# A change to a kernel

A Trainium2 kernel in raw Bass. Each change is traced through the code before it is run; then its result is given, and at the end why.

## The inputs

From the reference program:

~~~python
D_MODEL = 1024
BATCH = 1
SEQ = 1024
DEPTH = 2
CHUNK = 64
N_EVEN = (DEPTH + 1) // 2
N_ODD = DEPTH // 2
A_HEADS = 8
A_KV_HEADS = 2
A_HEAD_DIM = 64
A_WINDOW = 128
A_WIN_CHUNKS = A_WINDOW // CHUNK
ROPE_THETA = 10000.0
B_HEADS = 4
B_HEAD_DIM = 128
B_CONV = 4
NORM_EPS = 1e-6
C_WIDTH = D_MODEL
C_HEADS = 4
C_BLOCK = C_WIDTH // C_HEADS
C_CONV = 4
C_EXP = 8.0
N_GROUPS = 4
EXPERTS_PER_GROUP = 8
N_EXPERTS = N_GROUPS * EXPERTS_PER_GROUP
TOP_K_INNER = 2
D_EXPERT = 512
MOE_BLOCK = 128
DN_ALPHA = (2.0 * DEPTH) ** 0.25
DN_BETA = (8.0 * DEPTH) ** -0.25
LN_EPS = 1e-5
A_Q = A_HEADS * A_HEAD_DIM
A_KV = A_KV_HEADS * A_HEAD_DIM
B_W = B_HEADS * B_HEAD_DIM
HYB_IN = A_Q + 2 * A_KV + 4 * B_W + 2 * B_HEADS
HYB_MIX = A_Q + B_W
HYB_SPLITS = [A_Q, A_Q + A_KV, A_Q + 2 * A_KV, A_Q + 2 * A_KV + 3 * B_W,
              A_Q + 2 * A_KV + 4 * B_W, A_Q + 2 * A_KV + 4 * B_W + B_HEADS]
kernel_name = "hybrid_swa_deltanet_rglru_hmoe"
F32 = jnp.float32
~~~

The reference program's inputs, by name, type and shape:

~~~text
x: float32 [1, 1024, 1024]
positions: int32 [1, 1024]
hyb_w_in: float32 [1, 1024, 2824]
hyb_sinks: float32 [1, 8]
hyb_conv_w: float32 [1, 4, 1536]
hyb_a_log: float32 [1, 4]
hyb_dt_bias: float32 [1, 4]
hyb_norm_g: float32 [1, 128]
hyb_w_out: float32 [1, 1024, 1024]
rec_w_in: float32 [1, 1024, 2048]
rec_conv_w: float32 [1, 4, 1024]
rec_conv_b: float32 [1, 1024]
rec_w_a: float32 [1, 4, 256, 256]
rec_b_a: float32 [1, 1024]
rec_w_x: float32 [1, 4, 256, 256]
rec_b_x: float32 [1, 1024]
rec_lambda: float32 [1, 1024]
rec_w_out: float32 [1, 1024, 1024]
moe_rg_w: float32 [2, 1024, 4]
moe_rg_b: float32 [2, 4]
moe_re_w: float32 [2, 1024, 32]
moe_re_b: float32 [2, 32]
moe_w_gate: float32 [2, 32, 1024, 512]
moe_w_up: float32 [2, 32, 1024, 512]
moe_w_down: float32 [2, 32, 512, 1024]
ln_g: float32 [2, 2, 1024]
ln_b: float32 [2, 2, 1024]
~~~

## The kernel

This version passes the check below. Parts that the changes do not touch are left out, as marked.

~~~python
from contextlib import ExitStack
import numpy as np
import concourse.bass as bass
from concourse import mybir
from concourse.alu_op_type import AluOpType as ALU
ACT = mybir.ActivationFunctionType
# ... lines 7 to 12 stand in the diff
D = 1024
NT = SEQ // P
KC = D // P
HALF = 512
# ... lines 17 to 23 left out
EXPERTS = GROUPS * PER_GROUP
# ... lines 25 to 38 left out
def ahead(n, kinds):
    return sum(kind in kinds for kind in KIND[:n])
C_ID, C_UTRI, C_USTRICT, C_ONES = 0, P, 2 * P, 3 * P
C_AMASK = 4 * P
# ... lines 43 to 49 stand in the diff
R_ROUTE = 16 + P
N_ROW = R_ROUTE + 2 * ROUTES
def constants():
    c = np.zeros((P, N_CONST), np.float32)
# ... lines 54 to 57 left out
    c[:, C_USTRICT:C_USTRICT + P] = i < j
    c[:, C_ONES:C_ONES + P] = 1.0
    c[:, C_AMASK:C_AMASK + P] = np.where((i < P // 2) & (j < P // 2), -1e30, 0.0)
    half = A_HD // 2
    c[:, C_IOTA:C_IOTA + P] = j
# ... lines 63 to 69 stand in the diff
class Steps:
    def __init__(self, eng, sem, base=0):
        self.eng, self.sem, self.base, self.n = eng, sem, base, 0
    def link(self, ins):
        self.n += 1
        ins.then_inc(self.sem, 1)
        self.eng.wait_ge(self.sem, self.base + self.n)
def program(nc, a, out):
    ctx = ExitStack()
    with ctx:
        def sb(name, shape, dt=F32, scope=ctx):
            return scope.enter_context(nc.sbuf_tensor(name, shape, dt))
        def sb_both(name, shape, scope=ctx):
            with ExitStack() as passing:
                plain = sb(name, shape, scope=passing)
            return plain, sb(name + "_r", shape, F32R, scope=scope)
        stage_sems = []
        def sem(name):
            stage_sems.append(nc.alloc_semaphore(name))
            return stage_sems[-1]
        def end_stage():
            nc.clear_and_free_semaphores(list(stage_sems))
            nc.all_engine_barrier()
            stage_sems.clear()
        h_dram = nc.dram_tensor("h_rows", (SEQ, D), F32, kind="Internal").ap()
# ... lines 95 to 100 stand in the diff
        gates = sb("gates", [P, 2, NT])
# ... lines 102 to 108 stand in the diff
        hybrid(m, w_first)
        end_stage()
        place = (nc.sbuf_usable_end - 4 * KC * SEQ) // 64 * 64 - 4 * 2 * KC * P
        w_ch = tuple(nc.alloc_sbuf_tensor_at(x, [P, 2, KC, P], dt, offset=place) for x, dt in (("rw_ch", F32), ("rw_ch_r", F32R)))
        for layer in range(2):
            y = (hT, None, hT_r, None)
            if layer == 1:
                place = (nc.sbuf_usable_end - 4 * KC * SEQ) // 64 * 64
                gate = nc.alloc_sbuf_tensor_at("gelu", [P, KC, SEQ], F32, offset=place)
                gate_r = nc.alloc_sbuf_tensor_at("gelu_r", [P, KC, SEQ], F32R, offset=place)
                recurrent(m, gate, gate_r, w_ch)
                y = (gate, hT_r, gate_r, gate)
            experts = ExitStack()
            with experts:
                raw = sb(f"raw{layer}", [P, EARLY, PIECE], scope=experts)
                landed = [sem(f"landed{layer}{slot}") for slot in range(RAW)]
                route = Route(m, layer, experts)
                mix_and_route(m, layer, raw, landed, y, route, (w_first, w_first_r) if layer == 0 else None)
# ... lines 127 to 135 stand in the diff
    def c(self, at, n=P):
        return self.cst[:, at:at + n]
def log1p_steps(v, steps, out, e, z, z2, poly):
# ... lines 139 to 148 left out
def hybrid(m, w_out):
    nc, a, sb, sem = m.nc, m.a, m.sb, m.sem
    at_dram = nc.dram_tensor("key_products", (NT, B_HEADS, P // SUB, SUB, SUB), F32, kind="Internal").ap()
    bt_dram = nc.dram_tensor("beta_rows", (NT * B_HEADS, P), F32, kind="Internal").ap()
    t_dram = nc.dram_tensor("inverses", (2, NT, B_HEADS, P // SUB, SUB, SUB), F32, kind="Internal").ap()
    scope = ExitStack()
# ... lines 155 to 177 left out
def project(m, qT, kT, v_tok, z, bkq, bkq_r, vb, vb_r, beta, g_raw):
    nc, a, sb, sem, ps, hT = m.nc, m.a, m.sb, m.sem, m.ps, m.hT
    scope = ExitStack()
    with scope:
# ... lines 182 to 186 left out
        ones = sb("ones", [P, P], F32R, scope=scope)
# ... lines 188 to 218 left out
        with nc.Block() as block:
            @block.sync
            def _(sp):
                sp.dma_start(w_vs[:], a["w_vs"]).then_inc(s_wv, 16)
                for q in range(4):
                    cols = slice(2 * q * P, 2 * (q + 1) * P)
                    sp.dma_start(hT[:, :, cols], a["xT"][:, :, cols]).then_inc(s_x[q], 16)
                for k in range(2):
                    sp.dma_start(w_z[:, 4 * k:4 * k + 4, :], a["w_z"][:, 4 * k:4 * k + 4, :]).then_inc(s_wz[k], 16)
                sp.dma_start(m.cst[:], a["cst"]).then_inc(s_in, 16)
                sp.dma_start(m.rows[:], a["rows"].partition_broadcast(P)).then_inc(s_in, 16)
# ... lines 230 to 302 left out
            def _(act):
# ... lines 304 to 309 left out
                for g in range(2 * NT):
                    t = g % NT
                    if g < NT and g % 2 == 0:
# ... lines 313 to 315 left out
                        for chunks, high in x_hi_parts:
                            act.activation(high[:, :, cols], hT[:, chunks, cols], ACT.Copy).then_inc(x_taken, 1)
# ... lines 318 to 338 left out
                act.activation(soft[:, 5, 0:4], m.rows[:, R_ALOG:R_ALOG + 4], ACT.Exp).then_inc(soft_out, 1)
                act.activation(ones[:], m.c(C_ONES), ACT.Copy).then_inc(ones_out, 1)
# ... lines 341 to 373 left out
            def _(v):
# ... lines 375 to 377 left out
                for q in range(4):
                    cols = slice(2 * q * P, 2 * (q + 1) * P)
                    v.wait_ge(proj, 2 * q + 2)
                    for k, (chunks, high) in enumerate(x_hi_parts):
                        v.wait_ge(x_taken, 2 * q + k + 1)
                        take_low(v, x_lo[:, chunks, cols], hT[:, chunks, cols], high[:, :, cols]).then_inc(x_split, 1)
# ... lines 384 to 429 left out
                def finish_tile(n):
# ... lines 431 to 435 left out
                    both = ps[:, 4 + 2 * (n % 2):6 + 2 * (n % 2), :]
# ... lines 437 to 447 left out
                    else:
                        v.tensor_tensor(vb[:, :, i, :], both.rearrange("p u (t f) -> p (u t) f", f=P),
                                        beta[:, :, i:i + 1].to_broadcast([P, NT, P]), ALU.mult).then_inc(fin, 1)
                for n in range(N_CH):
                    kind, i = ORDER[n]
                    if kind != "r":
# ... lines 454 to 458 left out
                        for k in range(1, CONV):
                            ins = v.scalar_tensor_tensor(acc, raw[:, n % 2, k:k + SEQ], conv_w[:, i, k:k + 1], acc,
# ... lines 461 to 463 left out
                        ins.then_inc(conv, 1)
# ... lines 465 to 472 left out
def attention(m, qT, kT, v_tok, inverse, joins):
    nc, sb, sem, ps, hT = m.nc, m.sb, m.sem, m.ps, m.hT
    scope = ExitStack()
    C = P // 2
    with scope:
# ... lines 478 to 483 left out
        s_dve, s_v, before = sem("att_dve"), sem("att_v_back"), sem("att_v_zero")
# ... lines 485 to 488 left out
        with nc.Block() as block:
# ... lines 490 to 509 left out
            def _(pe):
                def scores(t):
                    if t >= 2:
                        pe.wait_ge(expd, t - 1)
                    for i in range(4):
                        for g in range(A_KV):
                            b = 64 * g
                            for half in range(2):
# ... lines 518 to 523 left out
                                else:
                                    first = t * P - C + C * half
# ... lines 526 to 635 left out
SUB = 32
def delta_keys(m, bkq, kbg, kg, attnT, beta, g_raw, Gc, glast, at_dram, bt_dram, s_sys, joins, inverse):
    nc, sb, sem, ps = m.nc, m.sb, m.sem, m.ps
    scope = ExitStack()
    H = B_HEADS
    with scope:
# ... lines 642 to 649 left out
        gb, relu, gexp, diff, expd, masked, qg_out = (sem(f"dk_{x}") for x in
            ("gb", "relu", "gexp", "diff", "exp", "mask", "qg"))
        kk, k_turned, at_out, attn_out, keys_out = (sem(f"dk_{x}") for x in ("kk", "k_turned", "at", "attn", "keys"))
        bank = lambda b: ps[:, b, :].rearrange("p (h w) -> p h w", w=P)
        col = lambda x: x[:, :, None].to_broadcast([P, H, P])
        span = lambda t: slice(t * P, (t + 1) * P)
        with nc.Block() as block:
# ... lines 657 to 713 left out
            def _(pool):
# ... lines 715 to 717 left out
                for t in range(NT):
                    j = t % 2
                    pool.wait_ge(expd, t + 1)
                    pool.tensor_tensor(decay[:, j], decay[:, j], m.cst[:, None, C_UTRI:C_UTRI + P].to_broadcast([P, H, P]),
                                       ALU.mult).then_inc(masked, 1)
                    pool.wait_ge(gexp, t + 1)
                    pool.wait_ge(kk, t + 1)
                    pool.tensor_tensor(bkq[:, 1, :, span(t)], bkq[:, 1, :, span(t)], expg[:, j], ALU.mult).then_inc(qg_out, 1)
            @block.vector
            def _(v):
# ... lines 728 to 737 left out
                for t in range(NT):
# ... lines 739 to 747 left out
                    v.wait_ge(masked, t + 1)
                    both = ps[:, 4 * j + 1:4 * j + 3, :].rearrange("p b (h a w) -> p (b h) a w", a=2, w=P)
                    v.tensor_tensor(bkq[:, 0, :, span(t)], both[:, :, 0, :], decay[:, j], ALU.mult).then_inc(at_out, 1)
                    v.tensor_tensor(attnT[:, :, span(t)], both[:, :, 1, :], decay[:, j], ALU.mult).then_inc(attn_out, 1)
            @block.sync
            def _(sp):
                sp.wait_ge(bt_out, 1)
                sp.dma_start(bt_dram, bT[:]).then_inc(s_sys, 16)
                for t in range(NT):
                    sp.wait_ge(at_out, t + 1)
                    for b in range(P // SUB):
                        rows = slice(SUB * b, SUB * (b + 1))
                        cols = slice(t * P + SUB * b, t * P + SUB * (b + 1))
                        sp.dma_start(at_dram[t, :, b].rearrange("h j i -> j h i"), bkq[rows, 0, :, cols]).then_inc(s_sys, 16)
class Inverse:
    def __init__(self, m, scope, at_dram, bt_dram, t_dram, s_sys, s_inv):
        sb, sem = m.sb, m.sem
        self.m, self.at_dram, self.bt_dram, self.t_dram = m, at_dram, bt_dram, t_dram
        self.A = sb("iv_a", [P, SUB, SUB], scope=scope)
        self.T = sb("iv_t", [P, SUB, SUB], scope=scope)
        self.part = sb("iv_part", [P, SUB * SUB // 4], scope=scope)
        self.b = sb("iv_b", [P, SUB], scope=scope)
        self.written, self.stored = s_sys, s_inv
        self.loaded, self.cleared, self.ready, self.turned = (sem(f"iv_{x}") for x in ("in", "cleared", "ready", "turned"))
# ... lines 772 to 788 left out
    def eliminate(self, v, steps, j):
        rows, cols = SUB - 1 - j, j + 1
        part = self.part[:, 0:rows * cols].rearrange("p (r c) -> p r c", c=cols)
# ... lines 792 to 794 left out
        ins = v.tensor_tensor(below, below, part, ALU.subtract)
        if j < SUB - 2:
            steps.link(ins)
        else:
            ins.then_inc(self.ready, 1)
# ... lines 800 to 807 left out
class Joins:
    def __init__(self, m, space, bkq, t_dram, s_inv):
        self.T, self.TT, self.C5 = (space[:, n] for n in range(3))
        self.bkq, self.t_dram, self.s_inv = bkq, t_dram, s_inv
        self.zero = m.sem("dn_zero")
        self.s_t, self.s_c5 = ([m.sem(f"dn_{x}_in{j}") for j in range(2)] for x in ("t", "c5"))
    def load_blocks(self, sp, t):
        j = t % 2
        for b in range(P // SUB):
            rows, cols = slice(SUB * b, SUB * (b + 1)), slice(SUB * (b % 2), SUB * (b % 2 + 1))
            for k, x in enumerate((self.T, self.TT)):
                sp.dma_start(x[rows, j, :, cols], self.t_dram[k, t, :, b].rearrange("h i c -> i h c")).then_inc(self.s_t[j], 16)
    def load_near(self, sp, t):
        j = t % 2
        for b in range(0, P // SUB, 2):
            rows = slice(SUB * b, SUB * (b + 1))
            sp.dma_start(self.C5[rows, j, :, SUB:], self.bkq[rows, 0, :, t * P + SUB * (b + 1):t * P + SUB * (b + 2)]
                         ).then_inc(self.s_c5[j], 16)
def delta_net(m, z, bkq, vb, kbg, kg, attnT, beta, glast, joins, w_out):
    nc, sb, sem, ps, hT = m.nc, m.sb, m.sem, m.ps, m.hT
    scope = ExitStack()
    H = B_HEADS
    PAIRS = NT // 2
    with scope:
        def tile(name, k=2):
            return sb(name, [P, k, H, P], scope=scope)
        C = P // 2
# ... lines 835 to 839 left out
        part = lambda b, rows, hd: ps[rows, b, hd * C:(hd + 1) * C]
# ... lines 841 to 849 left out
        span = lambda t: slice(t * P, (t + 1) * P)
        XB, TB = (lambda t: 2 * (t % 2)), (lambda t: 2 * (t % 2) + 1)
# ... lines 852 to 862 left out
        with nc.Block() as block:
# ... lines 864 to 961 left out
            def _(v):
# ... lines 963 to 967 left out
                def scale(t, mm, rows, dst, done):
                    v.wait_ge(mm, t + 1)
                    by_row = beta[rows, t, :, None].to_broadcast([rows.stop - rows.start, H, C])
                    v.tensor_tensor(dst[rows, t % 2], parts(XB(t), rows), by_row, ALU.mult).then_inc(done, 1)
                def join_first(t):
# ... lines 973 to 975 left out
                    for rows in BLOCKS_64:
                        ins = v.tensor_tensor(TT5[rows, j, :, rows], TT[rows, j], parts(TB(t), rows), ALU.subtract)
                    ins.then_inc(t5_out, 1)
# ... lines 979 to 985 left out
                def next_state(t):
# ... lines 987 to 990 left out
                    for hd in range(H):
                        ins = v.scalar_tensor_tensor(state[:, 1 - j, hd], state[:, j, hd], glast[:, t, hd:hd + 1],
                                                     head(KV, hd), ALU.mult, ALU.add)
                    ins.then_inc(s_out, 1)
# ... lines 995 to 1023 left out
            def _(act):
# ... lines 1025 to 1043 left out
                def copy_y(t):
                    act.wait_ge(y_turned, t + 1)
                    act.activation(hT[:, 4:8, span(t)], bank(YB), ACT.Copy, scale=norm_g[:, 0:1]).then_inc(y_done, 1)
# ... lines 1047 to 1054 left out
def recurrent(m, gate, gate_r, w_first):
    nc, a, sb, sem, ps, hT = m.nc, m.a, m.sb, m.sem, m.ps, m.hT
    scope = ExitStack()
    with scope:
# ... lines 1059 to 1082 left out
        with nc.Block() as block:
# ... lines 1084 to 1089 left out
            def _(sp):
                sp.dma_start(vec[:], a["rec_vec"]).then_inc(s_vec, 16)
                for n in range(2, N):
# ... lines 1093 to 1098 left out
                    if n in (KC, KC + 1):
                        for t in range(0, 6) if n == KC else range(6, NT):
                            sp.wait_ge(row_ready, t + 1)
                            sp.dma_start(m.h_dram[t * P:(t + 1) * P, :], m.h[:, t, :]).then_inc(rows_stored[t // 6], 16)
# ... lines 1103 to 1137 left out
            def _(act):
# ... lines 1139 to 1158 left out
                for c in range(KC):
                    act.activation(x_hi[:, c, :], hT[:, c, :], ACT.Copy).then_inc(x_taken, 1)
# ... lines 1161 to 1198 left out
            def _(v):
# ... lines 1200 to 1215 left out
                for c in range(KC):
                    v.wait_ge(x_taken, c + 1)
                    take_low(v, x_lo[:, c, :], hT[:, c, :], x_hi[:, c, :]).then_inc(x_split, 1)
# ... lines 1219 to 1228 left out
                for n in range(KC):
# ... lines 1230 to 1233 left out
                    for k in range(1, CONV):
                        ins = v.scalar_tensor_tensor(dst, raw[:, n % 2, k:k + SEQ], vec[:, k, n:n + 1], dst,
# ... lines 1236 to 1238 left out
                    ins.then_inc(conv, 1)
# ... lines 1240 to 1281 left out
class LayerNorm:
    def __init__(self, m, name, scope, g_row, b_row):
        self.h, self.g_row, self.b_row = m.h, g_row, b_row
        self.stats = m.sb(f"{name}_stats", [P, 2, 17], scope=scope)
        self.eps = m.sb(f"{name}_eps", [P, 1], scope=scope)
        self.varied, self.rooted, self.scaled, self.normed, self.gained, self.ready = (
            m.sem(f"{name}_{x}") for x in ("varied", "rooted", "scaled", "normed", "gained", "ready"))
# ... lines 1289 to 1312 left out
class Route:
    def __init__(self, m, layer, scope):
        sb = lambda x, shape: m.sb(f"{x}_rt{layer}", shape, scope=scope)
        self.lg = sb("lg", [P, NT, ROUTES])
        self.gmax = sb("gmax", [P, NT])
        self.top = sb("top", [P, 2, NT])
# ... lines 1319 to 1325 stand in the diff
    n_ = lambda x: f"{x}_o{layer}"
    with scope:
        w_out, w_lo = half_there if half_there else m.sb_both(n_("w_out"), [P, KC, D], scope=scope)
# ... lines 1329 to 1331 left out
        if y_hi is None:
            spent, y_hi = m.sb_both(n_("y_hi"), [P, KC, SEQ], scope=scope)
        ln = sb(n_("ln"), [P, 2, D], scope=scope)
        ln_col = sb(n_("ln_col"), [P, 2, KC], scope=scope)
        w_route = sb(n_("w_route"), [P, KC, ROUTES], scope=scope)
        stats = sb(n_("stats"), [P, 2, 17], scope=scope)
# ... lines 1338 to 1344 stand in the diff
        s_h = [sem(n_(f"h_in{t}")) for t in range(NT)]
        s_w = [sem(n_(f"w_in{n}")) for n in range(KC)]
        y_taken, y_split, w_taken, w_split = (sem(n_(x)) for x in ("y_taken", "y_split", "w_taken", "w_split"))
        proj, summed, varied, rooted, scaled = (sem(n_(x)) for x in ("proj", "summed", "varied", "rooted", "scaled"))
# ... lines 1349 to 1354 stand in the diff
        if half_there:
            order = [("y", 0)] + [("w", n) for n in range(KC)] + [("y", t) for t in range(1, NT)]
        LOW, HIGH = slice(0, KC // 2), slice(KC // 2, KC)
# ... lines 1358 to 1365 stand in the diff
        where = lambda k, part, n: ps[:, 6 + k % 2, part].rearrange("p (t r) -> p t r", t=4)[:, 0:n, :]
        batch_of = lambda t: 0 if t < 4 else 1 if t < LAST else 2
        SPLIT_FROM = LAST - 1
        FIRST_ROWS = len(order) - 3
        with nc.Block() as block:
# ... lines 1371 to 1377 left out
            def _(sp):
                for n in range(there, KC):
                    sp.dma_start(w_out[:, n, :], a["w_out"][layer][:, n, :]).then_inc(s_w[n], 16)
                residual = a["x"] if layer == 0 else m.h_dram
                for t in range(NT):
                    sp.dma_start(h[:, t, :], residual[span(t), :]).then_inc(s_h[t], 16)
# ... lines 1384 to 1389 left out
                for t in range(NT):
                    sp.wait_ge(ready, t + 1)
                    sp.dma_start(m.h_dram[t * P:(t + 1) * P, :], h[:, t, :]).then_inc(stored, 16)
                sp.wait_ge(stored, 16 * NT)
            @block.tensor
            def _(pe):
# ... lines 1396 to 1404 left out
                def turn(t):
                    pe.wait_ge(normed, t + 1)
                    if t == LAST:
# ... lines 1408 to 1415 left out
                def logits(t):
# ... lines 1417 to 1422 left out
                    for c in range(KC):
                        mm = pe.matmul(where(k, LG, 4)[:, t - BATCHES[k].start, :], hT[:, c, span(t)], w_route[:, c, :],
                                       start=(c == 0), stop=(c == KC - 1))
# ... lines 1426 to 1445 stand in the diff
                for t in range(NT):
                    pe.wait_ge(y_split, t + 1)
                    if t >= 2:
# ... lines 1449 to 1453 left out
                    elif t == LAST:
# ... lines 1455 to 1466 left out
                    if t and t < LAST:
                        logits(t - 1)
                    if t == LAST - 1:
                        rank(0)
                rank(1)
                idle(m, pe, 1, 2)
                turn(LAST)
                pe.wait_ge(summed, 2 * NT)
                table(0)
                logits(LAST)
                table(1)
                idle(m, pe, 1, 1)
                rank(2)
                idle(m, pe, 1, 1)
                table(2)
            @block.vector
            def _(v):
# ... lines 1484 to 1489 stand in the diff
                            v.wait_ge(y_taken, n + 1)
                            take_low(v, y_lo[:, :, span(n)], y_in[:, :, span(n)], y_hi[:, :, span(n)]).then_inc(y_split, 1)
                        else:
                            v.wait_ge(w_taken, n + 1)
                            take_low(v, w_lo[:, n, :], w_out[:, n, :], w_hi[:, n, :]).then_inc(w_split, 1)
                def normalise(t):
                    st = stats[:, t % 2]
                    v.wait_ge(s_h[t], 16)
                    for hf in range(2):
                        x = h[:, t, hf * HALF:(hf + 1) * HALF]
                        if t == LAST and hf:
# ... lines 1501 to 1505 left out
                        ins = v.bn_stats(st[:, 6 * hf:6 * hf + 6], x)
                    link(ins)
# ... lines 1508 to 1523 left out
                def evict(t):
                    v.wait_ge(turned, t + 1)
                    for c in range(4, KC):
                        ins = v.tensor_scalar(hT[:, c, span(t)], ps[:, 5, (c - 4) * P:(c - 3) * P],
                                              ln_col[:, 0, c:c + 1], ln_col[:, 1, c:c + 1], ALU.mult, ALU.add)
                    ins.then_inc(high_out, 1)
                bias = m.rows[:, R_ROUTE + layer * ROUTES:R_ROUTE + (layer + 1) * ROUTES]
                falling = cst[:, C_DOWN:C_DOWN + EXPERTS]
                def choose(k):
                    at = BATCHES[k]
                    n = at.stop - at.start
                    wide = lambda x, w: x[:, :, None].to_broadcast([P, n, w])
                    fall = lambda w: falling[:, None, 0:w].to_broadcast([P, n, w])
                    lg, f, sc = route.lg[:, at, :], few[:, 0:n, 0:GROUPS], score[:, 0:n, :]
                    v.wait_ge(scored, at.stop)
                    v.tensor_tensor(lg, where(k, LG, n), bias[:, None, :].to_broadcast([P, n, ROUTES]), ALU.add).then_inc(read, 1)
                    v.wait_ge(read, k + 1)
                    g, e = lg[:, :, 0:GROUPS], lg[:, :, GROUPS:]
                    link(v.tensor_reduce(route.gmax[:, at], g, AX, ALU.max))
                    link(v.tensor_tensor(f, g, wide(route.gmax[:, at], GROUPS), ALU.is_ge))
                    link(v.tensor_tensor(f, f, fall(GROUPS), ALU.mult))
                    link(v.tensor_reduce(few[:, 0:n, GROUPS], f, AX, ALU.max))
                    link(v.tensor_tensor(f, f, wide(few[:, 0:n, GROUPS], GROUPS), ALU.is_equal))
                    link(v.tensor_scalar(f, f, 1.0, 1e30, ALU.subtract, ALU.mult))
                    groups = e.rearrange("p t (g j) -> p t g j", j=PER_GROUP)
                    link(v.tensor_tensor(groups, f[:, :, :, None].to_broadcast([P, n, GROUPS, PER_GROUP]), groups, ALU.add))
                    for x in range(2):
                        one = route.one[:, x, at, :]
                        link(v.tensor_reduce(route.top[:, x, at], e, AX, ALU.max))
                        link(v.tensor_tensor(sc, e, wide(route.top[:, x, at], EXPERTS), ALU.is_ge))
                        link(v.tensor_tensor(sc, sc, fall(EXPERTS), ALU.mult))
                        link(v.tensor_reduce(route.down[:, x, at], sc, AX, ALU.max))
                        link(v.tensor_tensor(one, sc, wide(route.down[:, x, at], EXPERTS), ALU.is_equal))
                        if x == 0:
# ... lines 1558 to 1568 stand in the diff
                    one, hits = route.one[:, :, at, :], cand[:, :, 0:n, :]
                    ranks = where(k, RK, n)
                    v.wait_ge(ranked, k + 1)
                    link(v.tensor_tensor(hits, one, ranks[:, None, :, :].to_broadcast([P, 2, n, EXPERTS]), ALU.mult))
                    link(v.tensor_reduce(route.rank[:, :, at], hits, AX, ALU.add))
                    for t in range(at.start, at.stop):
# ... lines 1575 to 1582 stand in the diff
                split_operands(order[FIRST_ROWS:])
                for t in range(LAST):
                    if t:
# ... lines 1586 to 1589 left out
                    if t == LAST - 2:
                        choose(0)
                        count(0)
                    if t == LAST - 1:
                        evict(t)
                        place(0)
                normalise(LAST)
                gain(LAST)
                evict(LAST)
# ... lines 1599 to 1611 left out
            def _(act):
                for kind, n in order:
                    if kind == "y":
                        act.activation(y_hi[:, :, span(n)], y_in[:, :, span(n)], ACT.Copy).then_inc(y_taken, 1)
# ... lines 1616 to 1619 left out
                for t in range(NT):
# ... lines 1621 to 1630 left out
                    for c in range(KC if t < SPLIT_FROM else 4):
                        ins = act.activation(hT[:, c, span(t)], ps[:, 4 + c // 4, (c % 4) * P:(c % 4 + 1) * P], ACT.Identity,
                                             scale=ln_col[:, 0, c:c + 1], bias=ln_col[:, 1, c:c + 1])
                    ins.then_inc(low_out, 1)
def load_piece(sp, m, layer, e, k, dst, landed):
# ... lines 1636 to 1641 left out
    at = (k % 2) * steps
    sp.dma_start(dst.rearrange("p (c f) -> p c f", c=steps), src[:, at:at + steps, :]).then_inc(landed, 16)
class Overflow:
    def __init__(self, m, layer, route, scope):
        sb = lambda x, shape: m.sb(f"{x}_ov{layer}", shape, scope=scope)
        sem = lambda x: m.sem(f"{x}_ov{layer}")
        self.m, self.route = m, route
        spare = m.hT[:, 5, :]
# ... lines 1650 to 1659 stand in the diff
        self.ids = sb("ids", [1, TABLE + 1])
        self.cnt = sb("cnt", [1, NB, EXPERTS])
# ... lines 1662 to 1674 stand in the diff
        act.wait_ge(self.s_exp, 2)
        act.activation(self.g4[:], self.g4[:], ACT.Exp)
        act.activation(self.vd[:, 0, :], self.vd[:, 0, :], ACT.Exp).then_inc(self.exp_out, 1)
    def offsets(self, v):
        self.steps = steps = Steps(v, self.s_dve)
        m, rt, ov, link = self.m, self.route, self.ov, steps.link
        v.tensor_tensor(self.g4[:], rt.lg[:, :, 0:GROUPS], rt.gmax[:, :, None].to_broadcast([P, NT, GROUPS]), ALU.subtract
# ... lines 1682 to 1685 left out
        v.wait_ge(self.counted, 1)
# ... lines 1687 to 1691 left out
    def firsts(self, v):
        NK, link = 2 * NT, self.steps.link
        one = self.route.one[:].rearrange("p x t e -> p (x t) e")
        link(v.tensor_tensor(self.cand, one, self.ov[:, 2:3, :].to_broadcast([P, NK, EXPERTS]), ALU.mult))
        link(v.tensor_reduce(self.k[:, 0, :], self.cand, AX, ALU.add))
    def places(self, v):
        link = self.steps.link
        first, hi, bl, used, rank = (self.k[:, n, :] for n in range(5))
        ranks = self.route.rank[:].rearrange("p x t -> p (x t)")
# ... lines 1701 to 1704 left out
        v.tensor_tensor(bl, first, hi, ALU.add)
        v.scalar_tensor_tensor(rank, hi, -float(P), ranks, ALU.mult, ALU.add)
        link(v.tensor_scalar(used, hi, 1.0, None, ALU.min))
        link(v.tensor_tensor(bl, bl, used, ALU.mult))
        link(v.tensor_scalar(bl, bl, 1.0, None, ALU.subtract))
    def assign(self, v):
        m, link = self.m, self.steps.link
        NK, NB = 2 * NT, self.NB
        bl, rank = self.k[:, 2, :], self.k[:, 4, :]
# ... lines 1714 to 1722 stand in the diff
        link(v.tensor_tensor(cnt[:], inc[:, None, :].to_broadcast([1, NB, EXPERTS]),
                             cst[0:1, C_IOTA:C_IOTA + NB, None].to_broadcast([1, NB, EXPERTS]), ALU.is_le))
        link(v.tensor_reduce(ids[:, EXPERTS:TABLE], cnt[:], AX, ALU.add))
        link(v.tensor_scalar(ids[:, EXPERTS:TABLE], ids[:, EXPERTS:TABLE], float(EXPERTS - 1), None, ALU.min))
        link(v.tensor_copy(ids[:, 0:EXPERTS], cst[0:1, C_IOTA:C_IOTA + EXPERTS]))
        link(v.tensor_scalar(self.k[0:1, 0, 0:8], cst[0:1, C_STEP:C_STEP + 8], inc[:, EXPERTS - 1:EXPERTS], None, ALU.is_lt))
        link(v.tensor_reduce(ids[:, TABLE:], self.k[0:1, 0, 0:8], AX, ALU.add))
        link(v.tensor_scalar(ids[:, TABLE:], ids[:, TABLE:], float(EXPERTS // 2 - 2), None, ALU.add))
        v.tensor_copy(m.ctl[:], ids[:])
        v.wait_ge(self.tabled, 1)
        val, none, row = m.ps[:, 5, 0:NB], self.tab[:, 0, :], self.tab[:, 1, :]
        link(v.tensor_scalar(none, val, 0.0, float(NOBODY), ALU.is_equal, ALU.mult))
        link(v.scalar_tensor_tensor(row, val, -1.0, none, ALU.add, ALU.add))
        link(v.tensor_scalar(none, val, float(SEQ), -float(SEQ), ALU.is_gt, ALU.mult))
        link(v.tensor_tensor(self.tab[:, 2, :], row, none, ALU.add))
        v.tensor_copy(m.src_idx[:, EXPERTS:], self.tab[:, 2, :])
        v.tensor_copy(m.dst_idx[:, EXPERTS:], row).then_inc(self.ready, 1)
        v.wait_ge(self.ready, 1)
    def gate(self, v):
        link, gates, vd = self.steps.link, self.m.gates, self.vd
# ... lines 1743 to 1748 left out
def expert_blocks(m, layer, raw, landed, route, out, w_next):
    nc, a, sb, sem, ps, cst, hT = m.nc, m.a, m.sb, m.sem, m.ps, m.cst, m.hT
    scope = ExitStack()
    n_ = lambda x: f"{x}_e{layer}"
    with scope:
# ... lines 1754 to 1790 left out
        first = lambda q, j: start(q) and j == 0
        class Piece:
            def __init__(self, q, j, k):
                at = k if first(q, j) else 6 * j - 2 + k
                self.q, self.at = q, at
                self.raw, self.split = at % RAW, at % SPLIT
                self.early = start(q)
# ... lines 1798 to 1803 left out
        with nc.Block() as block:
# ... lines 1805 to 1832 left out
            def _(pool):
                last_token, last_row = pool.to_reg(SEQ - 1), pool.to_reg(2 * SEQ - 1)
                def gather(b, j, before):
                    if before is not None:
                        pool.wait_ge(gathered[j], 16 * before)
                    at = m.src_idx[:, b:b + 1] if before is None else idx[:, j, 0:1]
                    if before is not None:
                        pool.tensor_copy(at, m.src_idx[:, bass.ds(b, 1)]).then_inc(idx_src, 1)
# ... lines 1841 to 1845 left out
                def scatter(b, j, before):
# ... lines 1847 to 1849 left out
                    pool.tensor_copy(idx[:, j, 1:2], m.dst_idx[:, bass.ds(b, 1)]).then_inc(idx_dst, 1)
# ... lines 1851 to 1871 left out
            def _(pe):
# ... lines 1873 to 1884 left out
                def out_of_hidden(p, c0):
                    pe.wait_ge(split, p.number() + 1)
                    for c in range(c0, c0 + 2):
                        for half in range(2):
                            at = (c - c0) * D + half * HALF
# ... lines 1890 to 1932 left out
            def _(act):
# ... lines 1934 to 1949 left out
                def body(q, j):
# ... lines 1951 to 1958 left out
                    act.wait_ge(used, 2 if first(q, j) else 12 * q + 6 * j)
# ... lines 1960 to 2025 left out
def combine(m, layer, out, w_next, scope, y, ln, rows_there):
    nc, a, sb, sem, ps, h, hT = m.nc, m.a, m.sb, m.sem, m.ps, m.h, m.hT
    n_ = lambda x: f"{x}_c{layer}"
# ... lines 2029 to 2039 left out
    LAST = NT - 1
    span = lambda t: slice(t * P, (t + 1) * P)
# ... lines 2042 to 2048 left out
    def transfer(sp):
        sp.wait_ge(rows_there, 1)
        rows = m.y_dram.rearrange("(k t p) d -> t k p d", k=2, p=P)
        for t in range(NT):
            for k in range(2):
                sp.dma_start(y[:, t, k, :], rows[t, k]).then_inc(s_y[t][k], 16)
# ... lines 2055 to 2062 left out
        else:
            for t in range(LAST):
                sp.wait_ge(ready, t + 1)
                sp.dma_start(out[0][span(t), :], h[:, t, :]).then_inc(stored, 16)
            for hf in range(2):
                sp.wait_ge(last_ready, hf + 1)
                sp.dma_start(out[0][span(LAST), half(1 - hf)], h[:, LAST, half(1 - hf)]).then_inc(stored, 16)
# ... lines 2070 to 2099 left out
    def normalise(v):
        steps = Steps(v, s_dve)
        link = steps.link
        link(v.memset(eps[:], LN_EPS))
        for t in range(NT):
            for k in range(2):
                ins = v.tensor_scalar(diag[:, t, k, :], m.c(C_ID), m.gates[:, k, t:t + 1], None, ALU.mult)
            ins.then_inc(spread, 1)
# ... lines 2108 to 2113 left out
        for t in range(NT):
            st = stats[:, t % 2]
            for hf in range(2):
# ... lines 2117 to 2120 left out
                ins = v.bn_stats(st[:, 6 * hf:6 * hf + 6], x)
# ... lines 2122 to 2133 left out
        if last:
            for n, cols in enumerate((half(1), half(0))):
# ... lines 2136 to 2138 left out
                v.wait_ge(gained, LAST + n + 1)
                v.tensor_tensor(h[:, LAST, cols], h[:, LAST, cols], ln[:, 1, cols], ALU.add).then_inc(last_ready, 1)
        else:
            v.wait_ge(s_ln, 16)
            v.wait_ge(turned, NT)
            for c in range(4, KC):
                ins = v.tensor_scalar(hT[:, c, span(LAST)], ps[:, 7, (c - 4) * P:(c - 3) * P],
                                      ln_col[:, 0, c:c + 1], ln_col[:, 1, c:c + 1], ALU.mult, ALU.add)
            ins.then_inc(high_out, 1)
    def root_and_evict(act):
        def evict(t):
# ... lines 2150 to 2152 left out
            for c in range(KC if t < LAST else 4):
                ins = act.activation(hT[:, c, span(t)], ps[:, 4 + 2 * (t % 2) + c // 4, (c % 4) * P:(c % 4 + 1) * P],
                                     ACT.Identity, scale=ln_col[:, 0, c:c + 1], bias=ln_col[:, 1, c:c + 1])
            ins.then_inc(copied, 1)
# ... lines 2157 to 2217 left out
~~~

## The check

Each version is built for the chip and then run in the instruction-level simulator with its race detector on. The run must end, and the outputs must be finite and agree with the reference within bounds. A version can fail by a data race, a semaphore race, a deadlock, NaN or inf, wrong values, a read of memory that it has not written, or a refusal by the build. The simulator fills memory that was never written with NaN and refuses most reads of bytes that still belong to an earlier tile. The race detector takes semaphore waits and drains, with what follows from them, as order. Queue order serves between TensorE's matmuls and transposes, except in the row-tile case below; on another engine it does not order a compute instruction's write after an earlier compute instruction's read, whatever the distance. It also counts as data races, when nothing orders them, two engines on one PSUM bank and 32-partition quadrant, reads included; two matmuls from different row tiles of one tiling mode into one bank and quadrant; and two Pool instructions in which different Q7 cores both read or both write the same 16 partitions, the cores being counted from each operand's start partition. A wait on an engine's compute instruction covers its earlier compute instructions. Most reads of SBUF or PSUM bytes last written under another tensor's name are refused, padding included.

## Change 1, to the kernel above

~~~diff
--- before.py
+++ after.py
@@ -7,6 +7,7 @@
 F32 = mybir.dt.float32
 F32R = mybir.dt.float32r
 I32 = mybir.dt.int32
+BF16 = mybir.dt.bfloat16
 AX = mybir.AxisListType.X
 P = 128
 SEQ = 1024
@@ -43,7 +44,7 @@
 C_IOTA = C_AMASK + P
 C_INV = C_IOTA + P
 C_TOKEN = C_INV + 1
-C_STEP = C_TOKEN + 2 * NT
+C_STEP = C_TOKEN + 2 * 2 * NT
 C_DOWN = C_STEP + 8
 N_CONST = C_DOWN + EXPERTS
 R_SINK, R_ALOG, R_DT, R_NORM = 0, 8, 12, 16
@@ -63,7 +64,8 @@
     inv = np.float32(THETA) ** (-np.arange(half, dtype=np.float32) / np.float32(half))
     c[:, C_INV] = np.where(p % A_HD < half, -1.0, 1.0) * inv[p % half]
     for t in range(2 * NT):
-        c[:, C_TOKEN + t] = t * P + p + 1
+        c[:, C_TOKEN + 2 * t] = t * P
+        c[:, C_TOKEN + 2 * t + 1] = p + 1
     c[:, C_STEP:C_STEP + 8] = 2 * np.arange(8)
     c[:, C_DOWN:C_DOWN + EXPERTS] = 100 - np.arange(EXPERTS)
     return c
@@ -95,6 +97,8 @@
         y_dram = nc.dram_tensor("expert_rows", (2 * SEQ, D), F32, kind="Internal").ap()
         ps = ctx.enter_context(nc.psum_tensor("ps", [P, 8, HALF], F32))
         h, h_r = sb_both("h", [P, NT, D])
+        with ExitStack() as passing:
+            hT_b = sb("hT_b", [P, KC, 2 * SEQ], BF16, scope=passing)
         hT, hT_r = sb_both("hT", [P, KC, SEQ])
         cst = sb("cst", [P, N_CONST])
         rows = sb("rows", [P, N_ROW])
@@ -102,7 +106,7 @@
         src_idx = sb("src_idx", [P, TABLE], I32)
         dst_idx = sb("dst_idx", [P, TABLE], I32)
         ctl = sb("ctl", [1, TABLE + 1], I32)
-        m = Machine(nc, a, sb, sb_both, sem, ps, h, h_r, hT, hT_r, cst, rows, gates, src_idx, dst_idx, ctl, h_dram, y_dram)
+        m = Machine(nc, a, sb, sb_both, sem, ps, h, h_r, hT, hT_r, hT_b, cst, rows, gates, src_idx, dst_idx, ctl, h_dram, y_dram)
         at_end = (nc.sbuf_usable_end - 4 * KC * SEQ) // 64 * 64
         w_first = nc.alloc_sbuf_tensor_at("w_out_first", [P, KC, D], F32, offset=at_end)
         w_first_r = nc.alloc_sbuf_tensor_at("w_out_first_r", [P, KC, D], F32R, offset=at_end)
@@ -127,9 +131,9 @@
                 expert_blocks(m, layer, raw, landed, route, out if layer == 1 else None, w_ch[0])
             end_stage()
 class Machine:
-    def __init__(self, nc, a, sb, sb_both, sem, ps, h, h_r, hT, hT_r, cst, rows, gates, src_idx, dst_idx, ctl, h_dram, y_dram):
+    def __init__(self, nc, a, sb, sb_both, sem, ps, h, h_r, hT, hT_r, hT_b, cst, rows, gates, src_idx, dst_idx, ctl, h_dram, y_dram):
         self.nc, self.a, self.sb, self.sem = nc, a, sb, sem
-        self.sb_both, self.h_r, self.hT_r = sb_both, h_r, hT_r
+        self.sb_both, self.h_r, self.hT_r, self.hT_b = sb_both, h_r, hT_r, hT_b
         self.ps, self.h, self.hT, self.cst, self.rows = ps, h, hT, cst, rows
         self.gates, self.src_idx, self.dst_idx, self.ctl = gates, src_idx, dst_idx, ctl
         self.h_dram, self.y_dram = h_dram, y_dram
@@ -1319,7 +1323,7 @@
         self.down = sb("down", [P, 2, NT])
         self.rank = sb("rank", [P, 2, NT])
         self.one = sb("one", [P, 2, NT, EXPERTS])
-        self.seen = sb("seen", [P, 3, EXPERTS])
+        self.seen = sb("seen", [P, EXPERTS])
 def mix_and_route(m, layer, raw, landed, y, route, half_there):
     nc, a, sb, sem, ps, h, hT, cst = m.nc, m.a, m.sb, m.sem, m.ps, m.h, m.hT, m.cst
     scope = ExitStack()
@@ -1338,7 +1342,9 @@
         eps = sb(n_("eps"), [P, 1], scope=scope)
         few = sb(n_("few"), [P, 4, GROUPS + 1], scope=scope)
         score = sb(n_("score"), [P, 4, EXPERTS], scope=scope)
-        both = sb(n_("both"), [P, NT, EXPERTS], scope=scope)
+        both = sb(n_("both"), [P, NT, EXPERTS], BF16, scope=scope)
+        seen_before = sb(n_("seen_before"), [P, 2, EXPERTS], BF16, scope=scope)
+        masks = sb(n_("masks"), [P, 2, P], BF16, scope=scope)
         cand = sb(n_("cand"), [P, 2, 4, EXPERTS], scope=scope)
         tab = sb(n_("tab"), [P, 3, EXPERTS], scope=scope)
         s_wr, s_ln = sem(n_("w_route_in")), sem(n_("ln_in"))
@@ -1349,6 +1355,7 @@
         normed, high_normed, gained, ready, stored = (sem(n_(x)) for x in
             ("normed", "high_normed", "gained", "ready", "h_stored"))
         turned, low_out, high_out, scored, read = (sem(n_(x)) for x in ("turned", "low_out", "high_out", "scored", "read"))
+        masked, counted = sem(n_("masked")), sem(n_("counted"))
         chosen, ranked, placed, tabled, s_dve = (sem(n_(x)) for x in ("chosen", "ranked", "placed", "tabled", "dve"))
         order = [("y", 0), ("y", 1), ("w", 0), ("w", 1), ("y", 2), ("w", 2), ("w", 3), ("y", 3),
                  ("w", 4), ("w", 5), ("y", 4), ("w", 6), ("w", 7), ("y", 5), ("y", 6), ("y", 7)]
@@ -1358,8 +1365,9 @@
         span = lambda t: slice(t * P, (t + 1) * P)
         LAST = NT - 1
         xn = [spent[:, :, span(t)] for t in range(NT)]
-        slot = [hT[:, 0:2, span(t)] for t in range(NT)]
-        blk = [hT[:, 2, span(t)][:, 0:2 * EXPERTS].rearrange("p (x e) -> p x e", e=EXPERTS) for t in range(NT)]
+        slot = [m.hT_b[:, 0:2, 2 * t * P:(2 * t + 1) * P] for t in range(NT)]
+        blk = [m.hT_b[:, 2, 2 * t * P:(2 * t + 1) * P].rearrange("p (x k e) -> p x k e", k=2, e=EXPERTS) for t in range(NT)]
+        strict, all_ones = masks[:, 0, :], masks[:, 1, :]
         by_block = lambda x: x.rearrange("p (a w) -> p a w", w=P)
         BATCHES = [slice(0, 4), slice(4, 7), slice(7, 8)]
         LG, RK = slice(0, 4 * ROUTES), slice(4 * ROUTES, 4 * (ROUTES + EXPERTS))
@@ -1426,20 +1434,25 @@
                     mm.then_inc(scored, 1)
                 def rank(k):
                     pe.wait_ge(chosen, k + 1)
+                    if k:
+                        pe.wait_ge(counted, k)
+                    else:
+                        pe.wait_ge(masked, 1)
                     first = BATCHES[k].start
                     for t in range(first, BATCHES[k].stop):
                         out = where(k, RK, 4)[:, t - first, :]
-                        ones = ([route.seen[:, k - 1, :]] if k else []) + [both[:, b, :] for b in range(first, t)]
-                        mm = pe.matmul(out, m.c(C_USTRICT), both[:, t, :], start=True, stop=not ones)
+                        ones = ([seen_before[:, k - 1, :]] if k else []) + [both[:, b, :] for b in range(first, t)]
+                        mm = pe.matmul(out, strict, both[:, t, :], start=True, stop=not ones)
                         for n, x in enumerate(ones):
-                            mm = pe.matmul(out, m.c(C_ONES), x, start=False, stop=(n == len(ones) - 1))
+                            mm = pe.matmul(out, all_ones, x, start=False, stop=(n == len(ones) - 1))
                     mm.then_inc(ranked, 1)
                 def table(k):
                     pe.wait_ge(placed, k + 1)
                     for t in range(BATCHES[k].start, BATCHES[k].stop):
                         for x in range(2):
-                            mm = pe.matmul(ps[:, 0, 0:EXPERTS], slot[t][:, x, :], blk[t][:, x, :],
-                                           start=(t == 0 and x == 0), stop=(t == LAST and x == 1))
+                            for part in range(2):
+                                mm = pe.matmul(ps[:, 0, 0:EXPERTS], slot[t][:, x, :], blk[t][:, x, part, :],
+                                               start=(t == 0 and x == part == 0), stop=(t == LAST and x == part == 1))
                     if k == 2:
                         mm.then_inc(tabled, 1)
                 idle(m, pe, 7, 2 if half_there else 5)
@@ -1484,6 +1497,7 @@
                 steps = Steps(v, s_dve)
                 link = steps.link
                 link(v.memset(eps[:], LN_EPS))
+                v.tensor_copy(masks[:], cst[:, C_USTRICT:C_USTRICT + 2 * P].rearrange("p (k w) -> p k w", k=2)).then_inc(masked, 1)
                 def split_operands(some):
                     for kind, n in some:
                         if kind == "y":
@@ -1558,11 +1572,15 @@
                             link(v.scalar_tensor_tensor(e, one, -2e30, e, ALU.mult, ALU.add))
                     v.tensor_tensor(both[:, at, :], route.one[:, 0, at, :], route.one[:, 1, at, :], ALU.add).then_inc(chosen, 1)
                 def count(k):
-                    at, seen = BATCHES[k], route.seen[:, k, :]
+                    at, seen = BATCHES[k], route.seen[:]
                     v.wait_ge(chosen, k + 1)
                     link(v.tensor_reduce(seen, both[:, at, :].rearrange("p t e -> p e t"), AX, ALU.add))
-                    if k:
-                        link(v.tensor_tensor(seen, seen, route.seen[:, k - 1, :], ALU.add))
+                    if k == 2:
+                        link(v.tensor_tensor(seen, seen, seen_before[:, 1, :], ALU.add))
+                    elif k:
+                        v.tensor_tensor(seen_before[:, 1, :], seen, seen_before[:, 0, :], ALU.add).then_inc(counted, 1)
+                    else:
+                        v.tensor_copy(seen_before[:, 0, :], seen).then_inc(counted, 1)
                 def place(k):
                     at = BATCHES[k]
                     n = at.stop - at.start
@@ -1575,8 +1593,9 @@
                         for x in range(2):
                             v.tensor_scalar(slot[t][:, x, :], cst[:, C_IOTA:C_IOTA + P], route.rank[:, x, t:t + 1], None, ALU.is_equal)
                     for t in range(at.start, at.stop):
-                        token = cst[:, C_TOKEN + t:C_TOKEN + t + NT + 1:NT]
-                        ins = v.tensor_tensor(blk[t], route.one[:, :, t, :], token[:, :, None].to_broadcast([P, 2, EXPERTS]), ALU.mult)
+                        for x in range(2):
+                            token = cst[:, C_TOKEN + 2 * (x * NT + t):C_TOKEN + 2 * (x * NT + t + 1), None].to_broadcast([P, 2, EXPERTS])
+                            ins = v.tensor_tensor(blk[t][:, x], route.one[:, x, t:t + 1, :].to_broadcast([P, 2, EXPERTS]), token, ALU.mult)
                     ins.then_inc(placed, 1)
                 split_operands(order[:FIRST_ROWS])
                 normalise(0)
@@ -1650,10 +1669,10 @@
         cut = lambda at, n: spare[:, at:at + n]
         self.NB = NB = TABLE - EXPERTS
         self.cand = cut(0, 2 * NT * EXPERTS).rearrange("p (x e) -> p x e", e=EXPERTS)
-        self.blk = cut(512, 2 * NT * NB).rearrange("p (x e) -> p x e", e=NB)
+        self.blk = m.hT_b[:, 5, 2 * 512:2 * 512 + 2 * 2 * NT * NB].rearrange("p (x k e) -> p x k e", k=2, e=NB)
         self.ov = cut(800, 4 * EXPERTS).rearrange("p (k e) -> p k e", e=EXPERTS)
         self.tab = cut(928, 3 * NB).rearrange("p (k e) -> p k e", e=NB)
-        self.slot = m.hT[:, 2:4, :].rearrange("p a (b w) -> p (a b) w", w=P)
+        self.slot = m.hT_b[:, 2, :].rearrange("p (b w) -> p b w", w=P)
         self.k = sb("k", [P, 5, 2 * NT])
         self.g4 = sb("g4", [P, NT, GROUPS])
         self.vd = sb("vd", [P, 2, NT])
@@ -1662,13 +1681,14 @@
         self.counted, self.assigned, self.tabled, self.ready = sem("counted"), sem("assigned"), sem("tabled"), sem("ready")
         self.s_exp, self.exp_out, self.s_dve = sem("exp_in"), sem("exp_out"), sem("dve")
     def count(self, pe):
-        pe.matmul(self.m.ps[:, 5, 0:EXPERTS], self.m.c(C_ONES), self.route.seen[:, 2, :], start=True, stop=True
+        pe.matmul(self.m.ps[:, 5, 0:EXPERTS], self.m.c(C_ONES), self.route.seen[:], start=True, stop=True
                   ).then_inc(self.counted, 1)
     def table(self, pe, part):
         pe.wait_ge(self.assigned, 1)
         for x in range(part * NT, (part + 1) * NT):
-            mm = pe.matmul(self.m.ps[:, 5, 0:self.NB], self.slot[:, x, :], self.blk[:, x, :],
-                           start=(x == 0), stop=(x == 2 * NT - 1))
+            for k in range(2):
+                mm = pe.matmul(self.m.ps[:, 5, 0:self.NB], self.slot[:, x, :], self.blk[:, x, k, :],
+                               start=(x == k == 0), stop=(x == 2 * NT - 1 and k == 1))
         if part:
             mm.then_inc(self.tabled, 1)
     def exps(self, act):
@@ -1714,9 +1734,12 @@
         iota = lambda n: m.cst[:, None, C_IOTA:C_IOTA + n].to_broadcast([P, NK, n])
         wide = lambda x, n: x[:, :, None].to_broadcast([P, NK, n])
         v.tensor_tensor(self.slot, iota(P), wide(rank, P), ALU.is_equal)
-        link(v.tensor_tensor(self.blk, iota(NB), wide(bl, NB), ALU.is_equal))
-        v.tensor_tensor(self.blk, self.blk, m.cst[:, C_TOKEN:C_TOKEN + NK, None].to_broadcast([P, NK, NB]), ALU.mult
-                        ).then_inc(self.assigned, 1)
+        at_block = self.cand[:, :, 0:NB]
+        link(v.tensor_tensor(at_block, iota(NB), wide(bl, NB), ALU.is_equal))
+        for k in range(2):
+            token = m.cst[:, C_TOKEN + k:C_TOKEN + 2 * NK:2, None].to_broadcast([P, NK, NB])
+            ins = v.tensor_tensor(self.blk[:, :, k, :], at_block, token, ALU.mult)
+        ins.then_inc(self.assigned, 1)
     def finish(self, v):
         m, link, NB, ids, cnt = self.m, self.steps.link, self.NB, self.ids, self.cnt
         cst, inc = m.cst, self.ov[0:1, 1, :]
~~~

### Trace

1. Hunks in diff order.
 - A `BF16` name. `C_STEP` moves by 16 columns, because `C_TOKEN` now holds two columns per (choice, tile).
 - `constants()` splits each token into `t * P` and `p + 1`.
 - `hT_b`, a bf16 [128, 8, 2048] tensor, is placed before `hT` in a passing scope and handed through `Machine`.
 - `route.seen` goes from three slots to one.
 - `both` becomes bf16; `seen_before` [P,2,32] and `masks` [P,2,128] are new bf16 tiles; semaphores `masked` and `counted` are new.
 - `slot` and `blk` move to `hT_b`.
 - `rank` takes bf16 operands and new waits; `table` issues two matmuls per (t, x).
 - The vector engine copies `masks`; `count` and `place` are rewritten.
 - `Overflow` moves `blk` and `slot` to `hT_b`; its `table`, `count` and `assign` follow.

2. Constants. `C_TOKEN + 2 * t` for t in 0..15 reaches offset 31, and `C_STEP = C_TOKEN + 2 * 2 * NT` starts at 32, so no column is shared. The high part is 128·t, at most 1920, with a factor t of four bits; the low part is 1..128. Are both exact in bf16, with 8 significant bits? Yes, 128 being a power of two and 1..127 needing seven. `cst` grows by 64 bytes per partition, a small growth in a total that the printed lines do not form.

3. The alias. `hT_b` takes 8·2048·2 = 32768 bytes and `hT` 8·1024·4 = 32768. The passing scope closes before `sb_both("hT", ...)`, which releases its own plain tensor the same way before placing `hT_r`. Hence three names lie over one range. Chunk c, tile t of `hT` is at bytes 4096c + 512t, 512 long; `hT_b[:, c, 256t:256t+128]` is at 4096c + 512t, 256 long. Each slot therefore stays inside its tile's old bytes.

4. Who writes before each read under that name? `slot[t][:, x, :]` and `blk[t][:, x, part, :]` are written in `place` through `hT_b` and read in `table` through `hT_b`, after `pe.wait_ge(placed, k + 1)`. The `placed` increment is on the last `tensor_tensor`, and a wait on it covers the earlier `tensor_scalar` writes. The bytes written here were logits operands, read by TensorE for tiles 0..3 before `v.wait_ge(scored, at.stop)` in `choose(0)`. That wait precedes `place(0)`, so no write overtakes the read. In layer 1 `y_hi` is `hT_r` over the same bytes, but tile 7's part of it starts at 512·7 in each chunk, outside slots of tiles 0..6; tile 7's slot waits for its own scoring.

5. Shapes in `place`. For t = 5, x = 1: columns C_TOKEN+26 and +27, [P, 2, 1] broadcast to [P, 2, 32]; `route.one[:, 1, 5:6, :]` broadcast from [P,1,32]; the output `blk[5][:, 1]` is [P, 2, 32], since 128 = 2·2·32. The values are 13·128 and p + 1, whose sum equals the former token (x·NT + t)·128 + p + 1. The outputs are bf16 in SBUF from VectorE, which converts on write.

6. `table` flags. `x == part == 0` with t == 0 gives one start; `x == part == 1` at tile 7 gives one stop. Of 32 matmuls into bank 0, the first starts and the others accumulate. The Trainium skill's PSUM page says that a matmul without `first_mm` adds where the bit is set, which the first matmul sets for these columns. The 32 partial sums contain at most one token per (row, expert), kept in fp32, so 2048 survives. Both operands of every changed matmul are bf16.

7. `masks`. `C_USTRICT` is 2P and `C_ONES` 3P, so the slice of 2P columns gives strict then ones. The write increments `masked`; `rank(0)` waits for 1, and ranks 1 and 2 follow it on the same engine after that wait. The source `cst` was loaded in the hybrid stage, before a stage end.

8. Does `rank(k)` see `seen_before`? `count(0)` writes slot 0 and raises `counted` to 1; `rank(1)` waits for 1 and reads slot 0. `count(1)` writes slot 1 and raises it to 2; `rank(2)` waits for 2 and reads slot 1. Nobody writes either slot again. The counts are at most 4 and 7, exact in bf16. Can the new waits deadlock? `choose(0)` and `count(0)` are adjacent in the printed loop, and `count(0)` needs only `chosen` at 1. The later calls are left out; the former `rank(2)` read count 1's result behind `chosen` alone, an order that the old result needed as well.

9. The single `seen` is reused. In `count(0)` the copy reads `seen` and is not linked; `count(1)` overwrites it with a `tensor_reduce`. Is this a write after an unfinished read? Queue order does not serve, but `count(1)` first executes `v.wait_ge(chosen, 2)`, raised by a vector instruction issued later than the copy, and a wait covers earlier ones. `count(2)` waits for `chosen` 3, which with the call order of step 8 covers the add that read `seen`. The same waits make slot 0 and slot 1 visible to the vector reads in counts 1 and 2.

10. Reductions keep an fp32 output: `seen` is fp32, only its input `both` is bf16. The bf16 results are elementwise. The total in `count(2)` is linked, and `Overflow.count` multiplies fp32 ones by fp32 `seen`.

11. `Overflow`. `slot` is `hT_b[:, 2, :]`, 2048 elements as 16 blocks of 128, inside the former chunks 2:4. `blk` begins at element 1024, byte 2048 of chunk 5, the old 512·4, and takes 64·NB bytes, as before; `ov` still begins past it. `at_block` reuses `cand`: its reader in `firsts` is linked, and `places` ends with links before `assign`. Its write is linked before the two multiplies. The token slice with k = 1 runs from +1 to +32 by 2, which is 16 entries. The second multiply raises `assigned`, covering the slot and the first one; `table` starts at `x == k == 0` only.

12. Do later readers of `hT` meet bytes named `hT_b`? The printed `combine` evictions rewrite full spans through `hT`, and layer 1's `y_hi` spans are rewritten through `hT_r`. The expert body's `hT` uses are left out. Scratch space shrinks by 256 + 512 bytes against 128 + 512 added, so with `cst` the routing stage ends 64 bytes lower.

13. Forecast. No fault was found. The riskiest access is the overwrite of `route.seen` in `count(1)`, closed by `v.wait_ge(chosen, k + 1)`; next is the naming of `hT_b` bytes, closed by writes and reads through the same name. What remains open is unseen uses and the 64 extra bytes of `cst`.

Verdict before the run: it passes the check (chance of passing: 83 in 100).

### Result

The version passed the check. It also gave the right result on a Trainium2 chip.

## Why change 1 passed

A near version failed with a data race:

~~~text
RaceCondition: Single-core race (core 0)
READ(w_out_first_r_50) without proper synchronization with prior op WRITE(cand_o0) which is DVE instruction #533, but this READ is only synchronized with DVE instructions through #532.
Prior Instruction I-5119 : DVE TensorTensor wait:S[ranked_o0]>=1 out=[dt.float32@cand_o0_set:[[256, 128], [1, 256]]] in=[dt.float32@one_rt0_set:[[512, 128], [256, 2], [1, 128]], dt.float32@ps_set+3216:[[4096, 128], [0, 2], [1, 128]]] op=AluOpType.mult  update:S[dve_o0]++1
[cut]
~~~

From that version to this one:

~~~diff
--- before.py
+++ after.py
@@ -1346,6 +1346,4 @@
         seen_before = sb(n_("seen_before"), [P, 2, EXPERTS], BF16, scope=scope)
         masks = sb(n_("masks"), [P, 2, P], BF16, scope=scope)
-        slots = sb(n_("slots"), [P, NT, 2, P], BF16, scope=scope)
-        blks = sb(n_("blks"), [P, NT, 2, 2, EXPERTS], BF16, scope=scope)
         cand = sb(n_("cand"), [P, 2, 4, EXPERTS], scope=scope)
         tab = sb(n_("tab"), [P, 3, EXPERTS], scope=scope)
@@ -1368,4 +1366,6 @@
         LAST = NT - 1
         xn = [spent[:, :, span(t)] for t in range(NT)]
+        slot = [m.hT_b[:, 0:2, 2 * t * P:(2 * t + 1) * P] for t in range(NT)]
+        blk = [m.hT_b[:, 2, 2 * t * P:(2 * t + 1) * P].rearrange("p (x k e) -> p x k e", k=2, e=EXPERTS) for t in range(NT)]
         strict, all_ones = masks[:, 0, :], masks[:, 1, :]
         by_block = lambda x: x.rearrange("p (a w) -> p a w", w=P)
@@ -1452,5 +1452,5 @@
                         for x in range(2):
                             for part in range(2):
-                                mm = pe.matmul(ps[:, 0, 0:EXPERTS], slots[:, t, x, :], blks[:, t, x, part, :],
+                                mm = pe.matmul(ps[:, 0, 0:EXPERTS], slot[t][:, x, :], blk[t][:, x, part, :],
                                                start=(t == 0 and x == part == 0), stop=(t == LAST and x == part == 1))
                     if k == 2:
@@ -1592,9 +1592,9 @@
                     for t in range(at.start, at.stop):
                         for x in range(2):
-                            v.tensor_scalar(slots[:, t, x, :], cst[:, C_IOTA:C_IOTA + P], route.rank[:, x, t:t + 1], None, ALU.is_equal)
+                            v.tensor_scalar(slot[t][:, x, :], cst[:, C_IOTA:C_IOTA + P], route.rank[:, x, t:t + 1], None, ALU.is_equal)
                     for t in range(at.start, at.stop):
                         for x in range(2):
                             token = cst[:, C_TOKEN + 2 * (x * NT + t):C_TOKEN + 2 * (x * NT + t + 1), None].to_broadcast([P, 2, EXPERTS])
-                            ins = v.tensor_tensor(blks[:, t, x], route.one[:, x, t:t + 1, :].to_broadcast([P, 2, EXPERTS]), token, ALU.mult)
+                            ins = v.tensor_tensor(blk[t][:, x], route.one[:, x, t:t + 1, :].to_broadcast([P, 2, EXPERTS]), token, ALU.mult)
                     ins.then_inc(placed, 1)
                 split_operands(order[:FIRST_ROWS])
~~~

The place most easily broken is the end of the routing scratch in layer 0. `w_first` and `w_first_r` are put at the fixed offset `at_end`, outside the scoped tiles of `mix_and_route`, and layer 0 uses them as `w_out, w_lo`. Scratch that grows far enough runs into them.

The near version had two more tiles before `cand`: `slots`, 8·2·128 bf16 elements or 4096 bytes per partition, and `blks`, 8·2·2·32 or 2048 bytes. These 6144 bytes moved `cand` up. The message pairs the write of `cand_o0`, the linked `link(v.tensor_tensor(hits, one, ranks...` , with a read of `w_out_first_r`. For these two SBUF accesses, a write and a read, different names can be one race only where their bytes overlap. The reader is cut from the message; it is likely a projection matmul.

Here `slot` and `blk` are views of `m.hT_b`, which shares the bytes of `hT`. The rest of the change adds 128 + 512 bytes, removes 256 + 512 and enlarges `cst` by 64, so the end lies 64 bytes lower, padding aside. The reuse of `hT` bytes is ordered by `v.wait_ge(scored, at.stop)`.

The rule, that the detector flags unordered accesses to the same bytes whatever their names, comes from the check and the message. That the allocator lets scoped tiles overlap `at_end` is inferred from the message.

The trace in hindsight. The forecast was right. One sentence is false: step 6 says that both operands of every changed matmul are bf16, but the changed matmul in `Overflow.count` takes fp32 `C_ONES` and fp32 `route.seen`, as step 10 itself says; this did no harm. Step 12 decided it: removing 768 bytes and adding 640 leaves the scratch 128 smaller, and 64 lower after `cst`. It did not say what lay beyond, namely `w_first_r` at `at_end`, so the real risk closed by a sum whose purpose was not stated; step 13 ranked `route.seen` as riskiest instead. Step 4 correctly closed the other half, the reuse of `hT` bytes. Steps 8 and 9 leaned on left-out call order, and step 12 left the expert body's `hT` uses open; the pass settles these for the simulator, and the correct chip run agrees. The 64 bytes of `cst` caused no failure.

To carry over. When a change adds scoped tiles in a kernel that also places tensors at fixed offsets, add up the bytes against those offsets, since an overlap can surface as a race between differently named tensors rather than as a build refusal.
